# A change to a kernel

A Trainium2 kernel in raw Bass. Each change is traced through the code before it is run; then its result is given, and at the end why.

## The inputs

From the reference program:

~~~python
D_MODEL = 2048
BATCH = 1
SEQ = 256
DEPTH = 1
GRID_W = 64
CTX_LEN = 256
D_FF = 5632
N_MOD = 9
EPS = 1e-6
HG_WIDTH = D_MODEL // 2
HG_HEADS = 8
HG_DK = HG_WIDTH // HG_HEADS
HG_DV = HG_WIDTH // HG_HEADS
CHUNK = 64
HY_WIDTH = D_MODEL - HG_WIDTH
FILT_EMB = 33
FILT_ORDER = 64
DECAY_TARGET = 1e-2
DECAY_FAST_PCT = 0.3
DECAY_SLOW_PCT = 1.5
COL_Q = 3 * HG_WIDTH
COL_G = 4 * HG_WIDTH
COL_HY = 5 * HG_WIDTH
IN_COLS = 5 * HG_WIDTH + 3 * HY_WIDTH
kernel_name = 'hybrid_hgrn2_hyena_macaron_dit'
F32 = jnp.float32
_drawn_inputs = setup_inputs
def setup_inputs(seed: int = 0) -> dict:
    key = jax.random.key(seed)
    ks = iter(jax.random.split(key, 40))
    def nrm(shape, scale):
        return jax.random.normal(next(ks), shape, F32) * scale
    def gain(shape):
        return 1.0 + nrm(shape, 0.02)
    return {
        'x': nrm((BATCH, SEQ, D_MODEL), 1.0),
        'c': nrm((BATCH, D_MODEL), 1.0),
        'ctx': nrm((BATCH, CTX_LEN, D_MODEL), 1.0),
        'c_ctx': nrm((D_MODEL,), 1.0),
        'ada_w': nrm((DEPTH, D_MODEL, N_MOD * D_MODEL), D_MODEL ** -0.5),
        'ada_b': nrm((DEPTH, N_MOD * D_MODEL), 0.02),
        'norm_ffn1': gain((DEPTH, D_MODEL)),
        'ffn1_w1': nrm((DEPTH, D_MODEL, D_FF), D_MODEL ** -0.5),
        'ffn1_w3': nrm((DEPTH, D_MODEL, D_FF), D_MODEL ** -0.5),
        'ffn1_w2': nrm((DEPTH, D_FF, D_MODEL), D_FF ** -0.5),
        'norm_mix': gain((DEPTH, D_MODEL)),
        'w_in': nrm((DEPTH, D_MODEL, IN_COLS), D_MODEL ** -0.5),
        'hg_lb_logits': nrm((2, DEPTH + 1, HG_WIDTH), 0.5),
        'hg_norm': gain((DEPTH, HG_WIDTH)),
        'hy_conv_w': nrm((DEPTH, 3, 3 * HY_WIDTH), 3 ** -0.5),
        'hy_conv_b': nrm((DEPTH, 3 * HY_WIDTH), 0.02),
        'filt_w1': nrm((DEPTH, FILT_EMB, FILT_ORDER), FILT_EMB ** -0.5),
        'filt_b1': nrm((DEPTH, FILT_ORDER), 0.1),
        'filt_w2': nrm((DEPTH, FILT_ORDER, FILT_ORDER), FILT_ORDER ** -0.5),
        'filt_b2': nrm((DEPTH, FILT_ORDER), 0.1),
        'filt_w3': nrm((DEPTH, FILT_ORDER, FILT_ORDER), FILT_ORDER ** -0.5),
        'filt_b3': nrm((DEPTH, FILT_ORDER), 0.1),
        'filt_freq': 1.0 + nrm((DEPTH, FILT_ORDER), 0.1),
        'filt_w_out': nrm((DEPTH, FILT_ORDER, 4 * HY_WIDTH), FILT_ORDER ** -0.5),
        'hy_d': nrm((DEPTH, 2, HY_WIDTH), 0.1),
        'w_out': nrm((DEPTH, D_MODEL, D_MODEL), D_MODEL ** -0.5),
        'norm_ffn2': gain((DEPTH, D_MODEL)),
        'ffn2_w1': nrm((DEPTH, D_MODEL, D_FF), D_MODEL ** -0.5),
        'ffn2_w3': nrm((DEPTH, D_MODEL, D_FF), D_MODEL ** -0.5),
        'ffn2_w2': nrm((DEPTH, D_FF, D_MODEL), D_FF ** -0.5),
        'final_norm': gain((D_MODEL,)),
    }
def setup_inputs(seed=0):
    import zlib
    import numpy as np
    out = dict(_drawn_inputs(seed))
    spreads = {}
    factors = {'ctx': 3.244,
     'norm_ffn1': 5.679,
     'norm_mix': 4.281,
     'hg_norm': 22.471,
     'hy_conv_b': 64.0,
     'filt_b1': 4.866,
     'filt_b2': 3.637,
     'filt_b3': 4.102,
     'filt_freq': 8.0,
     'norm_ffn2': 22.208,
     'final_norm': 7.88}
    for name, (base, spread) in spreads.items():
        noise = np.random.default_rng([zlib.crc32(name.encode()), seed]).standard_normal(out[name].shape)
        drawn = base * np.exp(spread * noise) if base else spread * noise
        out[name] = __import__('jax').numpy.asarray(drawn.astype(out[name].dtype))
    for name, factor in factors.items():
        out[name] = (out[name] * factor).astype(out[name].dtype)
    return out
~~~

## The kernel

This version passes the check below. Parts that the changes do not touch are left out, as marked.

~~~python
from contextlib import ExitStack
import numpy as np
import concourse.bass as bass
from concourse import mybir
F32 = mybir.dt.float32
F32R = mybir.dt.float32r
I32 = mybir.dt.int32
ACT = mybir.ActivationFunctionType
ALU = mybir.AluOpType
P = 128
D = 2048
KB = D // P
SEQ = 256
CTX = 256
TB = SEQ // P
FF = 5632
CHUNK = 256
N_CHUNK = FF // CHUNK
N_MOD = 9
# ... lines 20 to 27 left out
FILT_ORDER = 64
LEVELS = 8
UNIT = 1024
RING = 4
# ... lines 32 to 34 left out
U_CTX = U_FFN1 + 12 * N_CHUNK
U_HG = U_CTX + 12 * PAIRS
U_HY = U_HG + 20 * PAIRS
U_OUT = U_HY + 12 * PAIRS
# ... lines 39 to 48 stand in the diff
    n2 = 2 * SEQ
    t = np.arange(SEQ, dtype=np.float64)
# ... lines 51 to 83 left out
    def __init__(self, base, it=0, per=0):
        self.base, self.it, self.per = base, it, per
    def slot(self, j):
        return j % RING
# ... lines 88 to 92 left out
def build(nc, i, out):
    with ExitStack() as life:
        def sem(name):
            return life.enter_context(nc.semaphore(name))
        def sb(name, shape, dt=F32, scope=life):
            return scope.enter_context(nc.sbuf_tensor(name, shape, dt))
# ... lines 99 to 105 left out
        ones_1 = sb("ones_1", [P, P])
        rows = [sb(f"rows{n}", [P, P]) for n in range(3)]
        cols = [sb(f"cols{n}", [P, P]) for n in range(3)]
        mods = sb("mods", [P, N_MOD, KB, 2])
        silu_c = sb("silu_c", [P, KB, 2])
        scale_a = sb("scale_a", [P, 3, KB, 2])
        gate = sb("gate", [P, 3, KB, 2])
# ... lines 113 to 115 left out
        lbe = sb("lbe", [P, 2, 2, HEADS])
        lbt = sb("lbt", [P, 2, HEADS])
# ... lines 118 to 128 stand in the diff
        first = ExitStack()
        dft = sb("dft", [P, T_COLS], scope=first)
        emb = sb("emb", [FILT_EMB, SEQ], scope=first)
        window = sb("window", [P, TB, HY], scope=first)
# ... lines 133 to 135 left out
        fout = sb("fout", [FILT_ORDER, 2, 512], scope=first)
        hyd_row = sb("hyd_row", [1, 512], scope=first)
        hid = [sb(f"hid{n}", [FILT_ORDER, SEQ], scope=first) for n in range(3)]
# ... lines 139 to 144 left out
        tabs = sb("tabs", [P, TB, 2, 512], scope=first)
        l1inv = sb("l1inv", [P, 512], scope=first)
        tsum = sb("tsum", [P, TB, 512], scope=first)
        tdif = sb("tdif", [P, TB, 512], scope=first)
# ... lines 149 to 223 left out
        bank = [life.enter_context(nc.psum_tensor(f"bank{n}", [P, 512], F32)) for n in range(8)]
        spec_dram = nc.dram_tensor("spec_spill", [2, P, 6, HY], F32, kind="Internal").ap()
        raw_in = [sem(f"raw_in{s}") for s in range(RING)]
        hi_done = sem("hi_done")
# ... lines 228 to 234 stand in the diff
        y_in = sem("y_in")
        tab_in = sem("tab_in")
# ... lines 237 to 248 left out
        fs_in = sem("fs_in")
        fs_taps_pe = sem("fs_taps_pe")
        fs_taps = sem("fs_taps")
        fs_abs = sem("fs_abs")
        fs_l1 = sem("fs_l1")
        fs_inv = sem("fs_inv")
        fs_norm = sem("fs_norm")
        fs_spec = sem("fs_spec")
        fs_out = sem("fs_out")
        fs_dma = sem("fs_dma")
# ... lines 259 to 262 left out
            return {n: sem(f"{tag}_{n}") for n in ("sq", "sum", "mean", "root", "rstd", "xn", "hi", "lo")}
        n1, nctx, nx, n2, nf = [norm_sems(t) for t in ("n1", "nc", "nx", "n2", "nf")]
        mod_done = sem("mod_done")
        def ffn_sems(tag):
            return {n: sem(f"{tag}_{n}") for n in ("silu", "gmul", "ghi", "glo", "bdone", "bfree")}
        fa, fb_ = ffn_sems("ffn1"), ffn_sems("ffn2")
# ... lines 269 to 275 left out
        ms = chain_sems("wout", ("hi", "lo", "res"))
# ... lines 277 to 283 left out
        def col_src(w, kg, c0):
            return w[kg * 4 * P:(kg + 1) * 4 * P, bass.ds(c0, 256)].rearrange("(k p) c -> p k c", p=P)
# ... lines 286 to 298 left out
        def three_pass(o, slot, c0, hi, lo, start, stop):
            nc.tensor.matmul(o, w_hi[slot][:, c0:c0 + P], hi, start=start, stop=False, skip_group_check=True)
            nc.tensor.matmul(o, w_hi[slot][:, c0:c0 + P], lo, start=False, stop=False, skip_group_check=True)
            return nc.tensor.matmul(o, w_lo[slot][:, c0:c0 + P], hi, start=False, stop=stop, skip_group_check=True)
        def col_unit(pe, un, j, kg, outs2, hi, lo, shared):
            pe.wait_ge(lo_done, un.number(j) + 1)
            for k in range(4):
                kb = 4 * kg + k
                for b in range(2):
                    last = three_pass(outs2[b], un.slot(j), k * 256 + b * P, hi(kb), lo(kb),
                                      kb == 0 and (b == 0 or not shared), kb == KB - 1)
            last.then_inc(w_used, 1)
# ... lines 311 to 323 left out
                    nc.vector.tensor_copy(sq_sum[:, 0:ntok], sq[0][:, 0:ntok]).then_inc(s["sum"], 1)
# ... lines 325 to 333 left out
        def modulate_dve(ve, s, which, src, lo, tcs):
# ... lines 335 to 346 left out
            for kb in range(KB):
# ... lines 348 to 355 left out
                ins.then_inc(s["lo"], 1)
        def modulate_act(ac, s, which, hi, tcs):
            shift = (0, 3, 6)[which]
            for kb in range(KB):
                ac.wait_ge(s["xn"], kb + 1)
                for t in range(len(tcs)):
                    ins = nc.scalar.activation(hi(t, kb), xn[kb % 2][:, t * 256:(t + 1) * 256], ACT.Identity,
                                               bias=mods[:, shift, kb, tcs[t]:tcs[t] + 1])
                ins.then_inc(s["hi"], 1)
        n1["hi_ap"] = lambda t, kb: h1_hi[:, t, kb, :]
# ... lines 366 to 379 stand in the diff
                load_unit(sy, un, j, col_src(w1 if j < 4 else w3, j % 4, 0))
            def body(un, c, ada, it):
                for j in range(12):
                    if j < 8:
# ... lines 384 to 432 stand in the diff
                    else:
                        last.then_inc(w_used, 1)
            un = Units(base)
            for j in range(8):
                up(un, j, None)
            def body(un, c, ada, it):
                for j in range(12):
                    if j < 8:
# ... lines 441 to 450 stand in the diff
                down(un, j, j, N_CHUNK - 1)
        def ffn_act(ac, s, base, sil, g, g_hi, ntok, loops):
            def silu(un, j, c):
                ac.wait_ge(w_used, used(un, j))
# ... lines 455 to 461 stand in the diff
                    nc.scalar.activation(g_hi[b][:], g[b][:], ACT.Copy).then_inc(s["ghi"], 1)
            un = Units(base)
            for j in range(8):
                round_unit(ac, un, j + AHEAD)
                if j == 3:
                    silu(un, j, 0)
            ghi(0)
# ... lines 469 to 474 stand in the diff
                        ac.wait_ge(w_used, used(un, j))
                        ghi(c + 1)
            ffn_loops(ac, base, body, loops)
            un = Units(base + 8 + 12 * (N_CHUNK - 1))
            for j in range(4):
# ... lines 480 to 498 stand in the diff
                        ve.wait_ge(s["bdone"], c * 12 + (3 * jj + q + 1))
                    else:
# ... lines 501 to 507 stand in the diff
            for j in range(8):
                rest_unit(ve, un, j + AHEAD)
            gmul(un, 7, 0)
            glo(0)
            def body(un, c, ada, it):
                for j in range(12):
                    rest_unit(ve, un, j + AHEAD)
                    if j == 7:
# ... lines 516 to 524 stand in the diff
            for j in range(4):
                if un.number(j + AHEAD) < U_END:
                    rest_unit(ve, un, j + AHEAD)
                add(un, j, j, N_CHUNK - 1)
# ... lines 529 to 547 left out
        def _(sy):
# ... lines 549 to 561 left out
            with sy.Fori(0, 2) as filt:
                for half in range(2):
                    sy.wait_ge(fs_taps_pe, filt * 8 + (half * 4 + 4))
                    for r in range(2):
                        sy.dma_start(fout[:, r, :],
                                     i["filt_w_out"][0][:, bass.ds(filt * (2 * HY) + (r * HY + half * 512), 512)]
                                     ).then_inc(fs_in, 16)
# ... lines 569 to 577 stand in the diff
                for j in range(12):
                    load_unit(sy, un, j, col_src(w_in, j % 4, it * 256 + HG_COLS[j // 4]))
            with sy.Fori(0, PAIRS) as it:
# ... lines 581 to 595 left out
            sy.wait_ge(fin["dma"], 16 * TB)
# ... lines 597 to 599 left out
        def _(po):
# ... lines 601 to 606 stand in the diff
                total = cg[:].rearrange("p d h t -> p d (h t)")
                for lv in range(LEVELS):
                    m = 1 << lv
                    if lv:
                        po.wait_ge(cs["sum"], it * 24 + 3 * lv)
                    pair = total.rearrange("p d (n s) -> p d n s", s=2)
                    behind, before = halves(csum[:, 0], m)[:, :, 0, :], halves(csum[:, 1], m)[:, :, 1, :]
                    shape = list(behind.shape)
                    nc.gpsimd.tensor_tensor(behind, behind, pair[:, 0, :, 1:2].to_broadcast(shape), ALU.add
                                            ).then_inc(cs["sum"], 1)
# ... lines 617 to 619 left out
                    nc.gpsimd.tensor_tensor(nxt, pair[:, :, :, 0], pair[:, :, :, 1], ALU.add).then_inc(cs["sum"], 1)
                    total = nxt
# ... lines 622 to 626 left out
            with po.Fori(0, PAIRS) as it:
                po.wait_ge(xs["init"], it + 1)
                po.wait_ge(xs["log"], it * 2 + 2)
                for lv in range(LEVELS):
# ... lines 631 to 635 left out
                    behind, before = halves(xe[:, 0], m), halves(xe[:, 1], m)
# ... lines 637 to 645 left out
            po.wait_ge(xs["mix"], 1 + PAIRS)
            po.dma_start(dfty[:], i["t_dft"]).then_inc(ys["tab"], 16)
            with po.Fori(0, PAIRS) as it:
                po.wait_ge(ys["specfree"], it + 1)
                for f in range(2):
                    po.dma_start(spec[:, f, :, :, :].rearrange("p a b c -> p (a b) c"),
                                 spec_dram[f][:, :, bass.ds(it * 256, 256)]).then_inc(ys["spec"], 16)
        SMALL = 16 * (len(ROWS) + 9)
        @block.tensor
# ... lines 655 to 660 stand in the diff
            for n in range(3):
# ... lines 662 to 664 left out
            for n in range(3):
                if n:
                    pe.wait_ge(fm_sin, n)
                nc.tensor.matmul(bank[0][0:FILT_ORDER, 0:SEQ], fw1[:] if n == 0 else fw23[:, n - 1, :],
                                 emb[:] if n == 0 else hid[n - 1][:], start=True, stop=True).then_inc(fm_pe, 1)
# ... lines 670 to 685 left out
            pe.wait_ge(tab_in, 32)
# ... lines 687 to 713 stand in the diff
                            ins = nc.tensor.matmul(bank[5 if (half * 5 + o) % 2 else 7][:],
# ... lines 715 to 723 stand in the diff
            ffn_pe(pe, fa, U_FFN1, lambda k: h1_hi[:, :, k, :], lambda k: h1_lo[:, :, k, :], g1_hi, g1_lo, 512, F1_LOOPS)
            norm_pe(pe, nctx, 256)
            pe.wait_ge(nctx["lo"], KB)
            with pe.Fori(0, PAIRS) as it:
# ... lines 728 to 791 left out
            with pe.Fori(0, PAIRS) as it:
# ... lines 793 to 797 left out
                for f in range(2):
# ... lines 799 to 816 left out
                    for b in range(2):
                        for n, (ri, fb) in enumerate(((0, 0), (0, 1), (1, 0), (1, 1))):
                            tab = (T_ITR, T_ITI)[ri] + fb * 256
# ... lines 820 to 842 left out
        @block.scalar
# ... lines 844 to 849 stand in the diff
            ac.wait_ge(lb_dve, 3)
            nc.scalar.activation(lbe[:], lbe[:], ACT.Exp).then_inc(lb_act, 1)
            for n in range(3):
                ac.wait_ge(fm_dve, 6 * (n + 1))
                nc.scalar.activation(hid[n][:], ang[n % 2][:], ACT.Sin).then_inc(fm_sin, 1)
            for g in range(16):
                ac.wait_ge(tr_done, g + 1)
                dst = x_res if g < 8 else y_res
                nc.scalar.activation(dst[:, 2 * (g % 8):2 * (g % 8) + 2, :].rearrange("p a c -> p (a c)"),
                                     bank[g % 4][:], ACT.Copy).then_inc(tr_out, 1)
            ac.wait_ge(tr_out, 16)
# ... lines 861 to 868 stand in the diff
                                             ).then_inc(fs_out, 1)
                    ac.wait_ge(fs_out, filt * 10 + (half * 5 + 7))
# ... lines 871 to 882 stand in the diff
                ac.wait_ge(w_used, value)
                nc.scalar.activation(k_ap, bank[b][:], ACT.Sigmoid, scale=-1.0)
                nc.scalar.activation(g_ap, bank[b][:], ACT.Sigmoid).then_inc(s["gate"], 1)
                ac.wait_ge(s["gate"], it * 2 + (d + 1))
                ac.wait_ge(s["cur"], it + 1)
                for h in range(2):
                    ins = nc.scalar.activation(g_ap[:, h * 256:(h + 1) * 256], g_ap[:, h * 256:(h + 1) * 256], ACT.Ln,
                                               scale=cur[:, 4 + 2 * d + h:5 + 2 * d + h], bias=cur[:, 2 * d + h:2 * d + h + 1])
                ins.then_inc(s["log"], 1)
                for h in range(2):
                    ins = nc.scalar.activation(k_ap[:, h * 256:(h + 1) * 256], k_ap[:, h * 256:(h + 1) * 256], ACT.Copy,
                                               scale=cur[:, 4 + 2 * d + h:5 + 2 * d + h])
# ... lines 895 to 956 left out
            with ac.Fori(0, PAIRS) as it:
                un = Units(U_HY, it, 12)
                for j in range(12):
                    round_unit(ac, un, j + AHEAD)
                    if j % 4 == 3:
# ... lines 962 to 964 left out
                        for b in range(2):
                            c0 = p * 8 + b * 4
                            ins = nc.scalar.activation(conv[:, p, b, :], bank[p][:, b * 256:(b + 1) * 256], ACT.Identity,
                                                       scale=y_cur[:, c0 + 1:c0 + 2], bias=y_cur[:, c0 + 3:c0 + 4])
                        ins.then_inc(ys["cb"], 1)
                for f in range(2):
                    ac.wait_ge(ys["tpe"], it * 2 + (f + 1))
                    nc.scalar.activation(flat(ut[:]), bank[3][:], ACT.Copy).then_inc(ys["ut"], 1)
            ac.wait_ge(ys["z"], 2 + 2 * PAIRS)
            for n in range(4):
                nc.scalar.activation(m_hi[:, 4 * n:4 * n + 4, :], mix[:, 4 * n:4 * n + 4, :], ACT.Copy).then_inc(ms["hi"], 1)
# ... lines 976 to 979 left out
            ac.wait_ge(ms["res"], 2 + KB // 2)
# ... lines 981 to 987 stand in the diff
                ac.wait_ge(fin["tr"], g + 1)
                nc.scalar.activation(xt[:, a, q * 512:(q + 1) * 512], bank[g % 4][:], ACT.Copy).then_inc(fin["ev"], 1)
# ... lines 990 to 995 stand in the diff
            ve.sem_inc(xs["pred"], 2)
            ve.sem_inc(ys["z"], 2)
            ve.sem_inc(ys["specfree"], 1)
            ve.sem_inc(ms["res"], 2)
            for n in range(3):
                ve.wait_ge(rows_t, n + 1)
                nc.vector.tensor_copy(cols[n][:, 0:N_COLS[n]], bank[n][:, 0:N_COLS[n]]).then_inc(cols_done, 1)
# ... lines 1003 to 1020 left out
            for part in range(3):
                for w in range(4):
                    c0 = w * 24 + part * 8
                    dst = hy_cols[:, :, part * 8:(part + 1) * 8].rearrange("p a (b w) -> p a b w", w=4)[:, :, :, w]
# ... lines 1025 to 1049 left out
                nc.vector.tensor_scalar(r[:], a[:], PI, -PI, ALU.min, ALU.max).then_inc(fm_dve, 1)
            norm_dve(ve, n1, 512)
# ... lines 1052 to 1069 stand in the diff
                    ve.wait_ge(fs_spec, filt * 10 + (half * 5 + 5))
                    nc.vector.tensor_tensor(tsum[:], taps[:, :, 0, :], taps[:, :, 1, :], ALU.add)
                    nc.vector.tensor_tensor(tdif[:], taps[:, :, 1, :], taps[:, :, 0, :], ALU.subtract).then_inc(fs_inv, 1)
                    ve.wait_ge(fs_inv, filt * 8 + (half * 4 + 2))
                    for a in range(TB):
                        nc.vector.tensor_tensor(tsum[:, a, :], tsum[:, a, :], l1inv[:], ALU.mult)
                        ins = nc.vector.tensor_tensor(tdif[:, a, :], tdif[:, a, :], l1inv[:], ALU.mult)
                        ins.then_inc(fs_inv, 1)
# ... lines 1078 to 1115 stand in the diff
            with ve.Fori(0, PAIRS) as it:
                un = Units(U_CTX, it, 12)
                ve.wait_ge(cs["stout"], it + 1)
                nc.vector.tensor_copy(c_cur[:], hg_cols[:, bass.ds(it, 1), :].rearrange("p a c -> p (a c)")).then_inc(cs["cur"], 1)
# ... lines 1120 to 1261 left out
~~~

## The check

Each version is built for the chip and then run in the instruction-level simulator with its race detector on. The run must end, and the outputs must be finite and agree with the reference within bounds. A version can fail by a data race, a semaphore race, a deadlock, NaN or inf, wrong values, a read of memory that it has not written, or a refusal by the build. The simulator fills memory that was never written with NaN and refuses most reads of bytes that still belong to an earlier tile. The race detector takes semaphore waits and drains, with what follows from them, as order. Queue order serves between TensorE's matmuls and transposes, except in the row-tile case below; on another engine it does not order a compute instruction's write after an earlier compute instruction's read, whatever the distance. It also counts as data races, when nothing orders them, two engines on one PSUM bank and 32-partition quadrant, reads included; two matmuls from different row tiles of one tiling mode into one bank and quadrant; and two Pool instructions in which different Q7 cores both read or both write the same 16 partitions, the cores being counted from each operand's start partition. A wait on an engine's compute instruction covers its earlier compute instructions. Most reads of SBUF or PSUM bytes last written under another tensor's name are refused, padding included.

## Change 1, to the kernel above

~~~diff
--- before.py
+++ after.py
@@ -39,10 +39,14 @@
 U_FFN2 = U_OUT + 4 * (KB // 2)
 U_END = U_FFN2 + 12 * N_CHUNK
 ADA_FIRST = 3
-ADA_LOOPS = 16
-ADA_PER = (N_MOD - ADA_FIRST) * (KB // 2) // ADA_LOOPS
+HALF = 1024
+ADA_FIRST_H = 2 * ADA_FIRST
+ADA_BOTH = 4
+ADA_LATENT = 8
 FILT_STEPS = 4
-ADA_STEP = ADA_FIRST * (KB // 2) // FILT_STEPS
+ADA_BODY = 3 * KB
+ADA_PE = (3, 6, 9, 12, 15)
+ADA_EW = KB - len(ADA_PE)
 T_COS, T_SIN, T_COSN, T_SINN, T_ITR, T_ITI = 0, 512, 1024, 1280, 1792, 2304
 T_COLS = 2816
 def shape_tables():
@@ -118,11 +122,15 @@
         hg_cols = sb("hg_cols", [P, PAIRS, 10])
         hy_cols = sb("hy_cols", [P, PAIRS, 24])
         states = sb("states", [P, PAIRS, 4, DK])
-        sq = [sb(f"sq{s}", [P, 512]) for s in range(2)]
+        ada_sum = [states[:, 2 * t:2 * t + 2].rearrange("p a n c -> p (a n c)") for t in range(2)]
+        sq2 = sb("sq2", [P, 2 * 512])
+        sq = [sq2[:, n * 512:(n + 1) * 512] for n in range(2)]
         sq_sum = sb("sq_sum", [P, 512])
         root = sb("root", [P, 512])
         rstd = sb("rstd", [P, 512])
-        xn = [sb(f"xn{s}", [P, 512]) for s in range(2)]
+        xn2 = sb("xn2", [P, 2 * 512])
+        xn = [xn2[:, n * 512:(n + 1) * 512] for n in range(2)]
+        ada_prod = [sq2, xn2]
         ffn1 = ExitStack()
         y_res = sb("y_res", [P, KB, CTX], scope=ffn1)
         ada_raw = [sb(f"ada_raw{s}", [P, UNIT], scope=ffn1) for s in range(RING)]
@@ -228,7 +236,11 @@
         lo_done = sem("lo_done")
         w_used = sem("w_used")
         ada_in = [sem(f"ada_in{s}") for s in range(RING)]
+        ada_x = sem("ada_x")
+        ada_c = sem("ada_c")
+        ada_add = sem("ada_add")
         ada_used = sem("ada_used")
+        ada_pe = sem("ada_pe")
         ada_out = sem("ada_out")
         small_in = sem("small_in")
         x_in = sem("x_in")
@@ -366,14 +378,15 @@
         nctx["hi_ap"] = lambda t, kb: hc_hi[:, kb, :]
         nx["hi_ap"] = lambda t, kb: hx_hi[:, kb, :]
         n2["hi_ap"] = lambda t, kb: h2_hi[:, kb, :]
-        def ffn_loops(eng, base, body, loops):
+        def ffn_loops(eng, base, body, loops, before=lambda ada: None):
             start = 0
             for count, ada in loops:
+                before(ada)
                 with eng.Fori(0, count) as it:
                     body(Units(base + 8 + 12 * start, it, 12), it + start if start else it, ada, it)
                 start += count
-        F1_LOOPS = ((ADA_LOOPS, True), (N_CHUNK - 1 - ADA_LOOPS, False))
-        F2_LOOPS = ((N_CHUNK - 1, False),)
+        F1_LOOPS = ((ADA_BOTH, 2), (ADA_LATENT, 1), (N_CHUNK - 1 - ADA_BOTH - ADA_LATENT, 0))
+        F2_LOOPS = ((N_CHUNK - 1, 0),)
         def ffn_sync(sy, base, w1, w3, w2, loops):
             un = Units(base)
             for j in range(8):
@@ -384,49 +397,101 @@
                         load_unit(sy, un, j, col_src(w1 if j < 4 else w3, j % 4, (c + 1) * CHUNK))
                     else:
                         load_unit(sy, un, j, row_src(w2, c, j - 8))
-                    if ada:
-                        load_ada(sy, ADA0 + j, it, 12, lambda pair: (it * ADA_PER + (pair + ADA_FIRST * KB // 2)) * 256, j)
-            ffn_loops(sy, base, body, loops)
+                    for m in ada_at(j) if ada else ():
+                        sy.wait_ge(ada_x, c * KB + (RING + ADA_FIRST_H * ADA_EW + m - 3))
+                        if ada == 2:
+                            sy.wait_ge(ada_c, c * KB + (RING + ADA_FIRST_H * ADA_EW + m - 3))
+                        load_ada(sy, m, c + ADA_FIRST_H)
+            def before(ada):
+                if ada == 1:
+                    sy.wait_ge(ada_c, RING + ADA_FIRST_H * ADA_EW + ADA_BOTH * KB)
+            if len(loops) > 1:
+                sy.wait_ge(ada_pe, 1 + ADA_FIRST_H)
+            ffn_loops(sy, base, body, loops, before)
             un = Units(base + 8 + 12 * (N_CHUNK - 1))
             for j in range(4):
                 load_unit(sy, un, j, row_src(w2, N_CHUNK - 1, j))
-        ADA0 = ADA_FIRST * KB // 2 * 4
         ada_w = i["ada_w"][0]
-        def load_ada(sy, n0, it, per, col, j):
-            sy.wait_ge(ada_used, it * per + (n0 + 1))
-            sy.dma_start(ada_raw[j % RING][:].rearrange("p (a c) -> p a c", a=4),
-                         col_src(ada_w, j % 4, col(j // 4))).then_inc(ada_in[j % RING], 16)
-        def ada_unit(pe, n0, it, per, j, to):
-            pe.wait_ge(ada_in[j % RING], (it * (per // RING) + (n0 // RING + 1)) * 16)
-            for k in range(4):
-                kb = 4 * (j % 4) + k
-                for b in range(2):
-                    last = nc.tensor.matmul(bank[to][:, 2 * b:2 * b + 2],
-                                            ada_raw[j % RING][:, k * 256 + b * P:k * 256 + (b + 1) * P],
-                                            silu_c[:, kb, :], start=(kb == 0 and b == 0), stop=(kb == KB - 1),
-                                            skip_group_check=True)
-            last.then_inc(ada_used, 1)
-        mods_flat = mods[:].rearrange("p m k t -> p (m k t)")
-        def ada_take(ve, used_value, pair, to):
-            ve.wait_ge(ada_used, used_value)
-            nc.vector.tensor_copy(mods_flat[:, bass.ds(pair * 4, 4)], bank[to][:, 0:4]).then_inc(ada_out, 1)
+        def ada_at(j):
+            return range(2 * j, 2 * j + 2) if j < 8 else ()
+        def load_ada(sy, m, half):
+            sy.dma_start(ada_raw[m % RING][:], ada_w[m % KB * P:(m % KB + 1) * P, bass.ds(half * HALF, HALF)]
+                         ).then_inc(ada_in[m % RING], 16)
+        def ada_landed(eng, m, first, it, per):
+            eng.wait_ge(ada_in[m % RING], (it * (per // RING) + ((first + m) // RING + 1)) * 16)
+        def ew_before(m):
+            return sum(n % KB not in ADA_PE for n in range(m))
+        def pe_before(m):
+            return m - ew_before(m)
+        def first_slot_free(sy, m, it):
+            last = m - RING
+            wrap = ADA_BODY if last < 0 else 0
+            if (last + wrap) % KB in ADA_PE:
+                value = pe_before(last + wrap + 1) - (pe_before(ADA_BODY) if wrap else 0)
+                sy.wait_ge(ada_used, it * pe_before(ADA_BODY) + (RING + value))
+            else:
+                value = ew_before(last + wrap + 1) - (ew_before(ADA_BODY) if wrap else 0)
+                sy.wait_ge(ada_x, it * ew_before(ADA_BODY) + (RING + value))
+                sy.wait_ge(ada_c, it * ew_before(ADA_BODY) + (RING + value))
+        def first_units(ms):
+            return [m for m in ms if m % KB not in ADA_PE]
+        def ada_vector(ve, m, x_done, half):
+            kb = m % KB
+            if kb == 0:
+                ve.wait_ge(ada_pe, half + 1)
+                nc.vector.tensor_scalar(ada_sum[0], ada_raw[m % RING][:], silu_c[:, kb, 0:1], None, ALU.mult
+                                        ).then_inc(ada_x, 1)
+            else:
+                ve.wait_ge(ada_x, x_done)
+                nc.vector.scalar_tensor_tensor(out=ada_sum[0], in0=ada_raw[m % RING][:], scalar=silu_c[:, kb, 0:1],
+                                               in1=ada_sum[0], op0=ALU.mult, op1=ALU.add).then_inc(ada_x, 1)
+        def ada_scalar(ac, m, n, added, half):
+            kb = m % KB
+            if kb == 0:
+                ac.wait_ge(ada_pe, half + 1)
+                dst = ada_sum[1]
+            else:
+                ac.wait_ge(ada_add, added)
+                dst = ada_prod[n % 2][:]
+            nc.scalar.activation(dst, ada_raw[m % RING][:], ACT.Copy, scale=silu_c[:, kb, 1:2]).then_inc(ada_c, 1)
+        def ada_gpsimd(po, n, c_done, added):
+            po.wait_ge(ada_c, c_done)
+            po.wait_ge(ada_add, added)
+            nc.gpsimd.tensor_tensor(ada_sum[1], ada_sum[1], ada_prod[n % 2][:], ALU.add).then_inc(ada_add, 1)
+        def ada_total(pe, to, streams, fresh):
+            for b in range(HALF // P):
+                for t in range(streams):
+                    ins = nc.tensor.matmul(bank[to][:, 2 * b + t:2 * b + t + 1], ada_sum[t][:, b * P:(b + 1) * P],
+                                           ones_1[:, 0:1], start=fresh and b == 0 and t == 0, stop=True,
+                                           skip_group_check=True)
+            ins.then_inc(ada_pe, 1)
+        mods_flat = mods[:].rearrange("p m k t -> p (m k) t")
+        def ada_take(ve, half, to, streams):
+            ve.wait_ge(ada_pe, half + 2)
+            nc.vector.tensor_copy(mods_flat[:, bass.ds(half * 8, 8), 0:streams],
+                                  bank[to][:, 0:16].rearrange("p (b t) -> p b t", t=2)[:, :, 0:streams]).then_inc(ada_out, 1)
+        DOWN = {512: (4, 5, 6), 256: (4, 5, 6, 7)}
+        def up_bank(b, ntok):
+            return bank[b][:, 0:ntok] if ntok == 512 else bank[b // 2][:, b % 2 * 256:(b % 2 + 1) * 256]
         def ffn_pe(pe, s, base, hi, lo, g_hi, g_lo, ntok, loops):
+            downs = DOWN[ntok]
             def out(b):
-                return bank[b][:, 0:ntok]
+                return up_bank(b, ntok)
             def up(un, j, c):
                 if c is not None and j in (0, 4):
                     pe.wait_ge(s["silu"] if j == 0 else s["gmul"], c * 2 + 2)
                 b0 = 0 if j < 4 else 2
-                col_unit(pe, un, j, j % 4, [out(b0), out(b0 + 1)], hi, lo, False)
+                col_unit(pe, un, j, j % 4, [out(b0), out(b0 + 1)], hi, lo, ntok == 256)
             def down(un, j, jj, c):
                 if jj == 0:
                     pe.wait_ge(s["glo"], c * 2 + 2)
                 pe.wait_ge(lo_done, un.number(j) + 1)
                 for q in range(4):
                     d = 4 * jj + q
-                    pe.wait_ge(s["bfree"], c * KB + (d + 1))
+                    before = d - len(downs) if d >= len(downs) else 15 - (15 - d) % len(downs) - KB
+                    pe.wait_ge(s["bfree"], c * KB + (before + 1 + KB))
                     for f in range(2):
-                        last = three_pass(bank[4 + d % 2][:, 0:ntok], un.slot(j), f * 512 + q * P,
+                        last = three_pass(bank[downs[d % len(downs)]][:, 0:ntok], un.slot(j), f * 512 + q * P,
                                           g_hi[f][:], g_lo[f][:], f == 0, f == 1)
                     if q < 3:
                         last.then_inc(s["bdone"], 1)
@@ -441,10 +506,12 @@
                         up(un, j, c)
                     else:
                         down(un, j, j - 8, c)
-                    if ada:
-                        if j % 4 == 0:
-                            pe.wait_ge(ada_out, it * ADA_PER + (ADA_FIRST * KB // 2 + j // 4 + 1 - (j > 0)))
-                        ada_unit(pe, ADA0 + j, it, 12, j, 6 + j // 4 % 2)
+                    if ada and j == 10:
+                        pe.wait_ge(ada_x, c * KB + (RING + ADA_FIRST_H * ADA_EW + KB))
+                        if ada == 2:
+                            pe.wait_ge(ada_add, c * (KB - 1) + (1 + ADA_FIRST_H * (ADA_EW - 1) + KB - 1))
+                        pe.wait_ge(ada_out, c + (ADA_FIRST_H + 1))
+                        ada_total(pe, 7, ada, True)
             ffn_loops(pe, base, body, loops)
             un = Units(base + 8 + 12 * (N_CHUNK - 1))
             for j in range(4):
@@ -455,7 +522,7 @@
                 for b in range(2):
                     if not (isinstance(c, int) and c == 0):
                         ac.wait_ge(s["gmul"], c * 2 + (b + 1 - 2))
-                    nc.scalar.activation(sil[b][:], bank[b][:, 0:ntok], ACT.Silu).then_inc(s["silu"], 1)
+                    nc.scalar.activation(sil[b][:], up_bank(b, ntok), ACT.Silu).then_inc(s["silu"], 1)
             def ghi(c):
                 for b in range(2):
                     ac.wait_ge(s["gmul"], c * 2 + (b + 1))
@@ -469,6 +536,10 @@
             def body(un, c, ada, it):
                 for j in range(12):
                     round_unit(ac, un, j + AHEAD)
+                    for m in ada_at(j) if ada == 2 else ():
+                        ada_landed(ac, m, ADA_FIRST_H * KB, c, KB)
+                        added = 0 if m <= 1 else m - 2
+                        ada_scalar(ac, m, m - 1, c * (KB - 1) + (1 + ADA_FIRST_H * (ADA_EW - 1) + added), c + ADA_FIRST_H)
                     if j == 3:
                         silu(un, j, c + 1)
                     if j == 11:
@@ -480,19 +551,20 @@
                 if un.number(j + AHEAD) < U_END:
                     round_unit(ac, un, j + AHEAD)
         def ffn_dve(ve, s, base, sil, g, g_hi, g_lo, ntok, res, gt, loops):
-            ve.sem_inc(s["bfree"], 2)
+            ve.sem_inc(s["bfree"], KB)
+            downs = DOWN[ntok]
             def gmul(un, j, c):
                 ve.wait_ge(w_used, used(un, j))
                 for b in range(2):
                     ve.wait_ge(s["silu"], c * 2 + (b + 1))
-                    nc.vector.tensor_tensor(g[b][:], sil[b][:], bank[2 + b][:, 0:ntok], ALU.mult).then_inc(s["gmul"], 1)
+                    nc.vector.tensor_tensor(g[b][:], sil[b][:], up_bank(2 + b, ntok), ALU.mult).then_inc(s["gmul"], 1)
             def glo(c):
                 for b in range(2):
                     ve.wait_ge(s["ghi"], c * 2 + (b + 1))
                     nc.vector.tensor_tensor(g_lo[b][:], g[b][:], g_hi[b][:].bitcast(F32), ALU.subtract).then_inc(s["glo"], 1)
             def add(un, j, jj, c):
                 if jj == 0:
-                    ve.wait_ge(s["bfree"], c * KB + 2)
+                    ve.wait_ge(s["bfree"], c * KB + KB)
                 for q in range(4):
                     d = 4 * jj + q
                     if q < 3:
@@ -501,7 +573,7 @@
                         ve.wait_ge(w_used, used(un, j))
                     for t, part in enumerate(res):
                         ins = nc.vector.scalar_tensor_tensor(
-                            out=part[:, d, :], in0=bank[4 + d % 2][:, t * 256:(t + 1) * 256],
+                            out=part[:, d, :], in0=bank[downs[d % len(downs)]][:, t * 256:(t + 1) * 256],
                             scalar=gate[:, gt, d, t:t + 1], in1=part[:, d, :], op0=ALU.mult, op1=ALU.add)
                     ins.then_inc(s["bfree"], 1)
             un = Units(base)
@@ -516,9 +588,11 @@
                         gmul(un, j, c + 1)
                     if j >= 8:
                         add(un, j, j - 8, c)
-                    if ada and j % 4 == 3:
-                        ada_take(ve, it * 12 + (ADA0 + j + 1 + RING),
-                                 it * ADA_PER + (ADA_FIRST * KB // 2 + j // 4), 6 + j // 4 % 2)
+                    for m in ada_at(j) if ada else ():
+                        ada_landed(ve, m, ADA_FIRST_H * KB, c, KB)
+                        ada_vector(ve, m, c * KB + (RING + ADA_FIRST_H * ADA_EW + m), c + ADA_FIRST_H)
+                if ada:
+                    ada_take(ve, c + ADA_FIRST_H, 7, ada)
                 glo(c + 1)
             ffn_loops(ve, base, body, loops)
             un = Units(base + 8 + 12 * (N_CHUNK - 1))
@@ -569,9 +643,9 @@
                     sy.wait_ge(fs_norm, filt * 2 + (half + 1))
                     sy.dma_start(hyd_row[:], i["hy_d"][0][bass.ds(filt, 1), half * 512:(half + 1) * 512]
                                  ).then_inc(fs_hyd, 16)
-                    for j in range(4 * ADA_STEP):
-                        load_ada(sy, half * 4 * ADA_STEP + j, filt, 8 * ADA_STEP,
-                                 lambda pair: (filt * (2 * ADA_STEP) + (half * ADA_STEP + pair)) * 256, j)
+                    for m in range(24 * half, 24 * half + 24):
+                        first_slot_free(sy, m, filt)
+                        load_ada(sy, m, filt * 3 + m // KB)
             ffn_sync(sy, U_FFN1, i["ffn1_w1"][0], i["ffn1_w3"][0], i["ffn1_w2"][0], F1_LOOPS)
             with sy.Fori(0, PAIRS) as it:
                 un = Units(U_CTX, it, 12)
@@ -601,6 +675,17 @@
             nc.gpsimd.memset(ones_d[:], 1.0 / D).then_inc(memsets, 1)
             nc.gpsimd.memset(ones_h[:], 1.0 / DK).then_inc(memsets, 1)
             nc.gpsimd.memset(ones_1[:], 1.0).then_inc(memsets, 1)
+            po.sem_inc(ada_add, 1)
+            with po.Fori(0, 2) as filt:
+                for m in first_units(range(ADA_BODY)):
+                    if m % KB:
+                        n = ew_before(m) - (m // KB + 1)
+                        ada_gpsimd(po, n, filt * (3 * ADA_EW) + (RING + ew_before(m) + 1),
+                                   filt * (3 * (ADA_EW - 1)) + (1 + n))
+            with po.Fori(0, ADA_BOTH) as it:
+                for m in range(1, KB):
+                    ada_gpsimd(po, m - 1, it * KB + (RING + ADA_FIRST_H * ADA_EW + m + 1),
+                               it * (KB - 1) + (1 + ADA_FIRST_H * (ADA_EW - 1) + m - 1))
             with po.Fori(0, PAIRS) as it:
                 po.wait_ge(cs["log"], it * 2 + 2)
                 po.wait_ge(cs["init"], it + 1)
@@ -655,6 +740,7 @@
         def _(pe):
             pe.sem_inc(w_used, RING)
             pe.sem_inc(ada_used, RING)
+            pe.sem_inc(ada_pe, 1)
             pe.sem_inc(fs_taps_pe, 4)
             pe.sem_inc(fs_spec, 5)
             pe.wait_ge(small_in, SMALL)
@@ -687,27 +773,21 @@
             pe.wait_ge(n1["root"], 1)
             with pe.Fori(0, 2) as filt:
                 for half in range(2):
-                    def ada_pairs(first, count):
-                        for pair in range(first, first + count):
-                            pe.wait_ge(ada_out, filt * (2 * ADA_STEP) + (half * ADA_STEP + pair + 1))
-                            for j in range(4 * pair, 4 * pair + 4):
-                                ada_unit(pe, half * 4 * ADA_STEP + j, filt, 8 * ADA_STEP, j, 6)
-                    ada_pairs(0, 1)
-                    pe.wait_ge(fs_in, filt * 64 + (half * 32 + 32))
-                    pe.wait_ge(fs_taps, filt * 8 + (half * 4 + 4))
-                    for a in range(TB):
-                        for r in range(2):
-                            nc.tensor.matmul(bank[2 * a + r][:], hid[2][:, a * P:(a + 1) * P], fout[:, r, :],
-                                             start=True, stop=True).then_inc(fs_taps_pe, 1)
-                    ada_pairs(1, 2)
-                    pe.wait_ge(fs_abs, filt * 2 + (half + 1))
-                    for n in range(4):
-                        ins = nc.tensor.matmul(bank[4][:], ones_1[:], tabs[:, n // 2, n % 2, :], start=(n == 0), stop=(n == 3))
-                    ins.then_inc(fs_l1, 1)
-                    ada_pairs(3, 1)
-                    pe.wait_ge(fs_norm, filt * 2 + (half + 2))
-                    for o, (tab, part) in enumerate(((T_COS, tsum), (T_COS + P, tsum), (T_SIN, tdif), (T_SIN + P, tdif),
-                                                     (T_COSN, tsum))):
+                    def units(*ms):
+                        for m in ms:
+                            if m % KB == ADA_PE[0]:
+                                pe.wait_ge(ada_out, filt * 3 + (m // KB + 1))
+                            ada_landed(pe, m, 0, filt, ADA_BODY)
+                            for b in range(HALF // P):
+                                ins = nc.tensor.matmul(bank[6][:, 2 * b:2 * b + 2], ada_raw[m % RING][:, b * P:(b + 1) * P],
+                                                       silu_c[:, m % KB, :], start=(m % KB == ADA_PE[0] and b == 0),
+                                                       stop=False, skip_group_check=True)
+                            ins.then_inc(ada_used, 1)
+                    def total(h):
+                        pe.wait_ge(ada_x, filt * (3 * ADA_EW) + (RING + (h + 1) * ADA_EW))
+                        pe.wait_ge(ada_add, filt * (3 * (ADA_EW - 1)) + (1 + (h + 1) * (ADA_EW - 1)))
+                        ada_total(pe, 6, 2, False)
+                    def spectra(o, tab, part):
                         pe.wait_ge(fs_out, filt * 10 + (half * 5 + o + 1))
                         for a in range(TB):
                             step = 256 if tab != T_COSN else P
@@ -715,9 +795,33 @@
                                                    dft[:, tab + a * step:tab + a * step + P], part[:, a, :],
                                                    start=(a == 0), stop=(a == 1))
                         ins.then_inc(fs_spec, 1)
-                        if o == 2:
-                            ada_pairs(4, 1)
-                    ada_pairs(5, 1)
+                    if half:
+                        units(25)
+                    pe.wait_ge(fs_in, filt * 64 + (half * 32 + 32))
+                    pe.wait_ge(fs_taps, filt * 8 + (half * 4 + 4))
+                    for a in range(TB):
+                        for r in range(2):
+                            nc.tensor.matmul(bank[2 * a + r][:], hid[2][:, a * P:(a + 1) * P], fout[:, r, :],
+                                             start=True, stop=True).then_inc(fs_taps_pe, 1)
+                    units(*((28, 31) if half else (3,)))
+                    if half:
+                        total(1)
+                    pe.wait_ge(fs_abs, filt * 2 + (half + 1))
+                    for n in range(4):
+                        ins = nc.tensor.matmul(bank[4][:], ones_1[:], tabs[:, n // 2, n % 2, :], start=(n == 0), stop=(n == 3))
+                    ins.then_inc(fs_l1, 1)
+                    units(*((35, 38) if half else (6, 9)))
+                    pe.wait_ge(fs_norm, filt * 2 + (half + 2))
+                    spectra(0, T_COS, tsum)
+                    spectra(1, T_COS + P, tsum)
+                    spectra(2, T_SIN, tdif)
+                    units(41 if half else 12)
+                    spectra(3, T_SIN + P, tdif)
+                    spectra(4, T_COSN, tsum)
+                    units(*((44, 47) if half else (15,)))
+                    total(2 if half else 0)
+                    if not half:
+                        units(19, 22)
             pe.wait_ge(fs_taps, 20)
             pe.wait_ge(fs_out, 22)
             pe.wait_ge(n1["lo"], KB)
@@ -844,6 +948,7 @@
         def _(ac):
             ac.sem_inc(cs["stout"], 1)
             ac.sem_inc(fs_out, 2)
+            ac.sem_inc(ada_c, RING)
             ac.wait_ge(cols_done, 3)
             nc.scalar.activation(silu_c[:, :, 0], cols[2][:, 96:112], ACT.Silu)
             nc.scalar.activation(silu_c[:, :, 1], cols[2][:, 112:128], ACT.Silu).then_inc(silu_done, 1)
@@ -861,8 +966,17 @@
             norm_act(ac, n1, [x_res, y_res], 512)
             with ac.Fori(0, 2) as filt:
                 for half in range(2):
+                    def products(first, end):
+                        for m in first_units(range(first, end)):
+                            ada_landed(ac, m, 0, filt, ADA_BODY)
+                            n = ew_before(m) - (m // KB + 1)
+                            ada_scalar(ac, m, n, filt * (3 * (ADA_EW - 1)) + (1 + max(n - 1, 0)), filt * 3 + m // KB)
+                    products(24 * half, 24 * half + 4)
                     ac.wait_ge(fs_tz, filt * 2 + (half + 1))
                     nc.scalar.activation(tabs[:], taps[:], ACT.Abs).then_inc(fs_abs, 1)
+                    products(24 * half + 4, 24 * half + 14)
+                    if half:
+                        ac.wait_ge(fs_dma, filt * 64 + 32)
                     for o in range(5):
                         ac.wait_ge(fs_spec, filt * 10 + (half * 5 + o + 6))
                         nc.scalar.activation(spec_out[:, o, :], bank[5 if (half * 5 + o) % 2 else 7][:], ACT.Copy
@@ -871,12 +985,13 @@
                     dst = spec_dram[bass.ds(filt, 1)].rearrange("a p s c -> (a p) s c")[:, :, half * 512:(half + 1) * 512]
                     ac.dma_start(dst[:, 0:5, :], spec_out[:]).then_inc(fs_dma, 16)
                     ac.dma_start(dst[:, 5:6, :], spec_out[:, 1:2, :]).then_inc(fs_dma, 16)
-                    ac.wait_ge(fs_dma, filt * 64 + (half * 32 + 32))
+                    products(24 * half + 14, 24 * half + 24)
+                ac.wait_ge(fs_dma, filt * 64 + 64)
             for j in range(AHEAD):
                 round_unit(ac, Units(0), j)
             modulate_act(ac, n1, 0, n1["hi_ap"], (0, 1))
             ffn_act(ac, fa, U_FFN1, s1, g1, g1_hi, 512, F1_LOOPS)
-            ac.wait_ge(fa["bfree"], 2 + KB * N_CHUNK)
+            ac.wait_ge(fa["bfree"], KB + KB * N_CHUNK)
             norm_act(ac, nctx, [y_res], 256)
             modulate_act(ac, nctx, 1, nctx["hi_ap"], (1,))
             def gates(s, it, d, b, k_ap, g_ap, cur, value):
@@ -981,7 +1096,7 @@
             norm_act(ac, n2, [x_res], 256)
             modulate_act(ac, n2, 2, n2["hi_ap"], (0,))
             ffn_act(ac, fb_, U_FFN2, s2, g2, g2_hi, 256, F2_LOOPS)
-            ac.wait_ge(fb_["bfree"], 2 + KB * N_CHUNK)
+            ac.wait_ge(fb_["bfree"], KB + KB * N_CHUNK)
             norm_act(ac, nf, [x_res], 256)
             for g in range(8):
                 a, q = g // 4, g % 4
@@ -990,6 +1105,7 @@
         @block.vector
         def _(ve):
             ve.sem_inc(ada_out, 1)
+            ve.sem_inc(ada_x, RING)
             ve.sem_inc(fs_taps, 4)
             ve.sem_inc(fs_norm, 1)
             ve.sem_inc(xs["mix"], 1)
@@ -1052,18 +1168,20 @@
             ve.wait_ge(tab_in, 32)
             with ve.Fori(0, 2) as filt:
                 for half in range(2):
-                    def take(pair):
-                        value = filt * (8 * ADA_STEP) + (half * 4 * ADA_STEP + 4 * pair + 4 + RING)
-                        ada_take(ve, value, filt * (2 * ADA_STEP) + (half * ADA_STEP + pair), 6)
-                    take(0)
+                    def sums(first, end):
+                        for m in first_units(range(24 * half + first, 24 * half + end)):
+                            ada_landed(ve, m, 0, filt, ADA_BODY)
+                            ada_vector(ve, m, filt * (3 * ADA_EW) + (RING + ew_before(m)), filt * 3 + m // KB)
+                    sums(0, 4)
                     for n in range(4):
                         ve.wait_ge(fs_taps_pe, filt * 8 + (half * 4 + n + 5))
                         nc.vector.tensor_tensor(taps[:, n // 2, n % 2, :], bank[n][:],
                                                 window[:, n // 2, half * 512:(half + 1) * 512], ALU.mult).then_inc(fs_taps, 1)
                     ve.wait_ge(fs_taps, filt * 8 + (half * 4 + 8))
                     nc.vector.memset(taps[0:1, 0, 1, :], 0.0).then_inc(fs_tz, 1)
-                    take(1)
-                    take(2)
+                    sums(4, 8)
+                    if half:
+                        ada_take(ve, filt * 3 + 1, 6, 2)
                     ve.wait_ge(fs_l1, filt * 2 + (half + 1))
                     nc.vector.reciprocal(l1inv[:], bank[4][:]).then_inc(fs_inv, 1)
                     ve.wait_ge(fs_tz, filt * 2 + (half + 1))
@@ -1078,38 +1196,40 @@
                     ve.wait_ge(fs_inv, filt * 8 + (half * 4 + 4))
                     ve.wait_ge(fs_hyd, filt * 32 + (half * 16 + 16))
                     nc.vector.tensor_tensor(tsum[0:1, 0, :], tsum[0:1, 0, :], hyd_row[:], ALU.add).then_inc(fs_norm, 1)
-                    take(3)
-                    take(4)
-                    take(5)
-            def finish_mods(m0, m1):
+                    sums(8, 16)
+                    if not half:
+                        ada_take(ve, filt * 3, 6, 2)
+                    sums(16, 24)
+                    if half:
+                        ada_take(ve, filt * 3 + 2, 6, 2)
+            def finish_mods(m0, m1, both):
                 for t in range(2):
-                    for m in range(m0, m1):
+                    for m in range(m0, m1 if t == 0 else both):
                         bias = cols[0][:, m * KB:(m + 1) * KB] if m < 8 else cols[1][:, 0:KB]
                         ins = nc.vector.tensor_tensor(mods[:, m, :, t], mods[:, m, :, t], bias, ALU.add)
                 ins.then_inc(mod_done, 1)
-            def norm_scale(which, m):
+            def norm_scale(which, m, streams):
                 g = C_GAIN[which]
-                for t in range(2):
-                    ins = nc.vector.scalar_tensor_tensor(out=scale_a[:, which, :, t], in0=mods[:, m, :, t], scalar=1.0,
-                                                         in1=cols[1][:, g:g + KB], op0=ALU.add, op1=ALU.mult)
-                return ins
-            ve.wait_ge(ada_out, 1 + ADA_FIRST * KB // 2)
-            finish_mods(0, ADA_FIRST)
+                for t in range(streams):
+                    nc.vector.scalar_tensor_tensor(out=scale_a[:, which, :, t], in0=mods[:, m, :, t], scalar=1.0,
+                                                   in1=cols[1][:, g:g + KB], op0=ALU.add, op1=ALU.mult)
+            ve.wait_ge(ada_out, 1 + ADA_FIRST_H)
+            finish_mods(0, ADA_FIRST, ADA_FIRST)
             ve.wait_ge(mod_done, 1)
-            norm_scale(0, 1)
+            norm_scale(0, 1, 2)
             nc.vector.tensor_scalar(gate[:, 0], mods[:, 2], 0.5, None, ALU.mult).then_inc(mod_done, 1)
             for j in range(AHEAD):
                 rest_unit(ve, Units(0), j)
             ve.wait_ge(mod_done, 2)
             modulate_dve(ve, n1, 0, [x_res, y_res], lambda t, kb: h1_lo[:, t, kb, :], (0, 1))
             ffn_dve(ve, fa, U_FFN1, s1, g1, g1_hi, g1_lo, 512, [x_res, y_res], 0, F1_LOOPS)
-            ve.wait_ge(ada_out, 1 + N_MOD * KB // 2)
-            finish_mods(ADA_FIRST, N_MOD)
+            ve.wait_ge(ada_out, 1 + 2 * N_MOD)
+            finish_mods(ADA_FIRST, N_MOD, 5)
             ve.wait_ge(mod_done, 3)
-            norm_scale(1, 4)
-            norm_scale(2, 7)
+            norm_scale(1, 4, 2)
+            norm_scale(2, 7, 1)
             nc.vector.tensor_copy(gate_x[:], mods[:, 5, :, 0])
-            nc.vector.tensor_scalar(gate[:, 2], mods[:, 8], 0.5, None, ALU.mult).then_inc(mod_done, 1)
+            nc.vector.tensor_scalar(gate[:, 2, :, 0], mods[:, 8, :, 0], 0.5, None, ALU.mult).then_inc(mod_done, 1)
             norm_dve(ve, nctx, 256)
             ve.wait_ge(mod_done, 4)
             modulate_dve(ve, nctx, 1, [y_res], lambda t, kb: hc_lo[:, kb, :], (1,))
~~~

### Trace

1. Hunks in order.
- Constants: halves of 1024 columns; 48 tiles per filter trip; PE tiles 3, 6, 9, 12, 15 of each 16, so ADA_EW = 11.
- Buffers: `ada_sum` views `states`; `sq2`/`xn2` double as `ada_prod`.
- Semaphores `ada_x`, `ada_c`, `ada_add`, `ada_pe`.
- `ffn_loops`: `before`; loops 4, 8 and the rest.
- SP/PE/DVE FFN bodies: ada loads, sums, `ada_total` into bank 7, take.
- Down banks 4,5,6 or 4,5,6,7; `bfree` starts at 16; FFN2 up outputs share banks 0 and 1.
- ACT FFN: `up_bank`, products. Pool: two add loops.
- Filter loop on SP, PE, ACT, DVE; the `fs_dma` wait moved.
- `finish_mods`, `norm_scale`, `gate`: stream 1 stops after m=4.

2. New views. `states[:, 2 * t:2 * t + 2]` is 2*4*128 = 1024 columns, matching HALF and UNIT. PAIRS sits in left-out lines; 8 heads in pairs give 4, so t=1 fits. `sq[0]` and `xn[0]` are slices that keep 512 columns. No space is added.

3. Ada load slots, first filter loop. m=0 gives last=-4, wrapped 44, 44%16=12, a PE tile: `ada_used >= it*15 + 4 - 1`. On trip 1 that is 18 = 4+14, and tile 44 is the 14th PE tile. m=1 maps to 45: `ada_x >= 33+4-1 = 36`, and 45 is the 32nd elementwise tile. m=3 maps to 47, needing 19 = 4+15. `ada_landed` counts 12 loads per slot per trip. One load per slot is in flight, since its reuse waits on every reader of the last tile. No early count is available.

4. Product ring. Tile m=1 has n=0, m=2 n=1, m=4 n=2 with `added` = 1+1, so add 0 is finished before `sq2` is rewritten. m=17 gives n = 12-2 = 10 and waits for 1+9. The next trip waits 30+1. Pool waits `ada_c >= 4+ew_before(m)+1`, and for the previous add through `ada_add`; its first add of a half thereby also sees ACT's kb=0 write of `ada_sum[1]`. kb=0 writes wait `ada_pe >= half+1`, after PE read the old sums.

5. Is `silu_c` visible to DVE, which now reads it? ACT writes it before its first `Sin`; PE's second filter matmul has `pe.wait_ge(fm_sin, n)`. DVE's fm steps then follow `fm_pe` (their waits are left out, but `norm_dve` through "root" gives the same order). ACT's own read follows `fm_dve` >= 12. This read is ordered.

6. Is `sq2`/`xn2` reuse ordered? `norm_act(n1)` ends before the products, and its root follows PE's mean, which follows DVE's sum of squares. `modulate_dve` writes xn only after `ada_out >= 7`, which follows `ada_pe`, before which PE waited `ada_add`, hence Pool's reads. In FFN1, ACT's rewrite comes after `silu(un, j, 0)`, whose `w_used` follows PE's `n1["lo"] >= KB`. After FFN1, `norm_act(nctx)` waits `bfree`, which DVE raises after the last two-stream take. Each direction has a semaphore chain.

7. Bank 6. Tiles 3,6,9,12,15 accumulate; `start` only at tile 3, b=0. The Trainium skill's PSUM page says this clears bits over the bank, and later columns overwrite, then add. `total` with `fresh=False` adds one column per stream onto those sums. Tiles 19,22,25,28,31 precede total(1); 35,38,41,44,47 precede total(2). Tile 19 waits `ada_out >= 2`, tile 35 waits 3, tile 3 of trip 1 waits 4, so DVE's read is finished before the new start.

8. Does the filter loop lock? Half 0: DVE and ACT do 0,1,2; PE taps, tile 3; DVE tz, 4,5,7; ACT abs, then 4,5,7. PE's l1 needs only abs; PE 6 and 9 need tiles 2 and 5 consumed. DVE normalises and does 8, which frees load 12; ACT 13 needs load 13, which needs PE 9. ACT then evicts spectra, PE does 12 and 15, ACT 14, total(0). Then 16 onward; PE 22 needs 18, done by both.
Half 1: DVE's take of half 1 comes before the l1 wait. total(1) needs ACT 29 and 30, which follow abs, which follows DVE's tz, already issued. PE 38 needs DVE 34, after normalisation, which needs only l1 and hyd. PE 41 needs 37, in ACT's first batch; load 43 needs ACT 39, after eviction, for which PE needs no later tile than 41. PE 47 then needs 43. It moves.

9. `fs_dma`: before half 1's evictions it waits 32 of this trip, and the end waits 64, so both stores have finished reading `spec_out`.

10. FFN1 ada. SP waits `ada_pe >= 7`, so old slots are free; load m waits `c*16+4+66+m-3`, that is tile m-4. For c=0 m=4: 71, the first sum. For c=3 m=15: 48+82 = 130, tile 11. ACT products restart n at 0 with m=1 waiting `c*15+61`, all earlier adds. Before the one-stream loop SP waits `ada_c` = 4+66+64, ACT's last read.

11. Can SP lock against DVE there? SP at step j loads weight unit j, then needs tiles 2j-4 and 2j-3, consumed at DVE/ACT step j-2, after `rest_unit(ve, un, j + AHEAD)` of that step, unit j-2+AHEAD. With AHEAD of 2 that is unit j, already loaded. With 3 it would be unit j+1, and SP at j=2 would wait for DVE step 0, itself waiting for unit 3. AHEAD's definition is left out; the printed lines do not show a lock, and an AHEAD of 2 meets the schedule exactly. This stays an open risk. Other links: `before(1)` needs ACT step 7, whose unit 9 is loaded; PE's total at j=10 needs DVE step 7; `ada_take` follows `add` of unit 11, which PE issues after the total.

12. Bank 7 in FFN1 is outside 4,5,6; its earlier spectrum reads are covered by `pe.wait_ge(fs_out, 22)`. c=0 waits `ada_out >= 7` = 1+6.

13. Down ring. Three banks: d=0 gives before=-1, value c*16+16, so d=15 (bank 4) of the prior chunk is read; d=1 gives 14, d=13; d=2 gives 15, d=14; d=3 gives 17. Four banks: d=0 gives 13, d=12. The initial 16 serves c=0. `add` waits c*16+16, the whole prior chunk. ACT's end waits 16+16*N_CHUNK.

14. Shared up banks in FFN2. Only kb=0,b=0 starts; b=1's columns find clear bits and overwrite. PE rewrites bank 0 after both silus and bank 1 after both gmuls, while ACT reads bank 0 and PE writes bank 1. No collision.

15. Unwritten bytes. Halves 6..9 give m=3,4 both streams; 10..17 give m=5..8 stream 0. Readers: `finish_mods(3, 9, 5)`, `norm_scale(2, 7, 1)`, `gate_x` from `mods[:, 5, :, 0]`, `gate[:, 2, :, 0]`, and n2 with tcs `(0,)`. `res` has one part in FFN2. Nothing reads stream 1 there. Column `half*1024 + b*128` lands at block half*8+b, as the take writes.

16. Weighing. No counter, bank or view is found wrong. The riskiest new access is the `ada_prod` rewrite in `sq2`/`xn2`, closed by `ac.wait_ge(ada_add, added)`; the remaining danger is a deadlock if the unseen AHEAD exceeds 2. The forecast is a pass.

Verdict before the run: it passes the check (chance of passing: 72 in 100).

### Result

The version passed the check.

## Why change 1 passed

A near version deadlocked:

~~~text
DeadlockException: Deadlock detected!
simulate(): machine quiescent with 38 timeline(s) still parked — deadlock:
  Core 0: ACT waits for PE, PE waits for SP, SP waits for ACT.
  The program has branches, so an instruction said to be still to come may never run.
  Core 0: ACT is stuck at I-7108 (Activation, kernel.py:980): fs_spec (Sem140) is 13 and must be >= 14. PE
~~~

From that version to this one:

~~~diff
--- before.py
+++ after.py
@@ -379,7 +379,8 @@
         nx["hi_ap"] = lambda t, kb: hx_hi[:, kb, :]
         n2["hi_ap"] = lambda t, kb: h2_hi[:, kb, :]
-        def ffn_loops(eng, base, body, loops):
+        def ffn_loops(eng, base, body, loops, before=lambda ada: None):
             start = 0
             for count, ada in loops:
+                before(ada)
                 with eng.Fori(0, count) as it:
                     body(Units(base + 8 + 12 * start, it, 12), it + start if start else it, ada, it)
@@ -402,9 +403,10 @@
                             sy.wait_ge(ada_c, c * KB + (RING + ADA_FIRST_H * ADA_EW + m - 3))
                         load_ada(sy, m, c + ADA_FIRST_H)
-                if ada == 2:
-                    sy.wait_ge(ada_c, c * KB + (RING + ADA_FIRST_H * ADA_EW + KB))
+            def before(ada):
+                if ada == 1:
+                    sy.wait_ge(ada_c, RING + ADA_FIRST_H * ADA_EW + ADA_BOTH * KB)
             if len(loops) > 1:
                 sy.wait_ge(ada_pe, 1 + ADA_FIRST_H)
-            ffn_loops(sy, base, body, loops)
+            ffn_loops(sy, base, body, loops, before)
             un = Units(base + 8 + 12 * (N_CHUNK - 1))
             for j in range(4):
@@ -973,5 +975,5 @@
                     ac.wait_ge(fs_tz, filt * 2 + (half + 1))
                     nc.scalar.activation(tabs[:], taps[:], ACT.Abs).then_inc(fs_abs, 1)
-                    products(24 * half + 4, 24 * half + 13)
+                    products(24 * half + 4, 24 * half + 14)
                     if half:
                         ac.wait_ge(fs_dma, filt * 64 + 32)
@@ -984,5 +986,5 @@
                     ac.dma_start(dst[:, 0:5, :], spec_out[:]).then_inc(fs_dma, 16)
                     ac.dma_start(dst[:, 5:6, :], spec_out[:, 1:2, :]).then_inc(fs_dma, 16)
-                    products(24 * half + 13, 24 * half + 24)
+                    products(24 * half + 14, 24 * half + 24)
                 ac.wait_ge(fs_dma, filt * 64 + 64)
             for j in range(AHEAD):
~~~

The tightest place is half 1 of the filter loop. PE runs `units(41 if half else 12)` between `spectra(2, T_SIN, tdif)` and `spectra(3, T_SIN + P, tdif)`. Tile 41 uses ring slot 1, last held by tile 37. Since 37 % 16 = 5 is not in `ADA_PE`, SP waits on `ada_x` and `ada_c` for that tile before loading 41.

Here `products(24 * half + 4, 24 * half + 14)` covers 28 to 37, so ACT posts tile 37 before its first spectrum wait.

In the near version the bound 13 stopped at tile 36. ACT then had to evict all five spectra before 37: its fourth waits for 14, while `fs_spec` stands at 5 initial + 5 from half 0 + 3 = 13. That is the message's count, first filter trip, half 1. PE waits for SP's load of 41, SP for ACT's 37, ACT for PE's fourth spectrum.

Half 0 was safe under either bound: tile 12 needs 8. The extra tile 13 adds no cycle, as its load needs PE tile 9, issued before the spectra.

The deciding rule comes from the code's wait counts, with the cycle named by the message: a wait holds back what its engine issues later. The tile numbers in the cycle are read from the code, where a count of 13 places PE at `units(41 if half else 12)`; the message prints the three engines and the counter.

The trace in hindsight. The forecast was right. Step 8 decided it: "PE 41 needs 37, in ACT's first batch". Recounted, that batch, ACT's second in half 1 and its last before the spectra, is 28 to 37, so 37 is its last tile, and PE needs nothing beyond 41 before the fifth spectrum.

Step 16 put the remaining deadlock danger in AHEAD, whereas the near version locked at the boundary step 8 had checked. Steps 2 (PAIRS), 5 (the fm waits of DVE) and 11 (AHEAD) rested on left-out lines. The pass settles in the simulator that AHEAD allows the FFN1 schedule and that no order the detector follows is missing; its value stays unprinted. A run on the chip: not run.

To carry over. When tile work sharing a ring is interleaved with another producer-consumer chain, take each load awaited in mid-chain, find the tile that held its slot, and check that every engine reading that tile does so before its own wait on the later part of the chain. Test the batch bounds in each half separately.
